# A change to a kernel

A Trainium2 kernel in Tile. Each change is traced through the code before it is run; then its result is given, and at the end why.

## The inputs

From the reference program:

~~~python
D_MODEL = 1024
BATCH = 1
SEQ = 1024
DEPTH = 2
N_A_LAYERS = DEPTH // 2
N_B_LAYERS = DEPTH - N_A_LAYERS
D_FF = 4 * D_MODEL
A_HEADS = 4
A_QK_DIM = D_MODEL // (2 * A_HEADS)
A_V_DIM = D_MODEL // A_HEADS
A_CHUNK = 64
A_Q_COLS = A_HEADS * A_QK_DIM
A_V_COLS = A_HEADS * A_V_DIM
A_IN_COLS = 2 * A_Q_COLS + 2 * A_V_COLS + 2 * A_HEADS
B_HEADS = 8
B_HEAD_DIM = D_MODEL // (2 * B_HEADS)
B_V_DIM = 2 * B_HEAD_DIM
B_Q_COLS = B_HEADS * 2 * B_HEAD_DIM
B_K_COLS = B_HEADS * 2 * B_HEAD_DIM
B_KV_COLS = B_K_COLS + B_HEADS * B_V_DIM
Q_BLOCK = 128
ROPE_THETA = 500000.0
ROPE_DIM = B_HEAD_DIM // 4
NORM_EPS = 1e-6
SUBLN_EPS = 1e-5
kernel_name = "yoco_mlstm_diffattn_hybrid"
~~~

The reference program's inputs, by name, type and shape:

~~~text
x: float32 [1, 1024, 1024]
c: float32 [1, 1024]
positions: int32 [1, 1024]
ada_w: float32 [2, 1024, 6144]
ada_b: float32 [2, 6144]
norm_mix_g: float32 [2, 1024]
norm_mlp_g: float32 [2, 1024]
mlp_w_up: float32 [2, 1024, 4096]
mlp_w_down: float32 [2, 4096, 1024]
mlstm_w_in: float32 [1, 1024, 3080]
mlstm_b_gates: float32 [1, 2, 4]
mlstm_head_g: float32 [1, 1024]
mlstm_w_out: float32 [1, 1024, 1024]
kv_norm_g: float32 [1024]
kv_ada_w: float32 [1024, 2048]
kv_ada_b: float32 [2048]
kv_w: float32 [1024, 2048]
diff_w_q: float32 [1, 1024, 1024]
diff_lambda: float32 [1, 4, 64]
diff_subln_g: float32 [1, 128]
diff_w_out: float32 [1, 1024, 1024]
final_norm_g: float32 [1024]
~~~

## The kernel

This version passes the check below. Parts that the changes do not touch are left out, as marked.

~~~python
import math
from contextlib import ExitStack
import concourse.bass as bass
import concourse.tile as tile
from concourse import mybir
from concourse._compat import with_exitstack
F32 = mybir.dt.float32
F32R = mybir.dt.float32r
I32 = mybir.dt.int32
AF = mybir.ActivationFunctionType
ALU = mybir.AluOpType
AX = mybir.AxisListType
PSUM = bass.MemoryType.PSUM
DRAM = bass.MemoryType.DRAM
P = 128
T = 1024
D = 1024
NB = D // P
HT = 512
AH, DK, DV = 4, 128, 256
VW = DV + 2
NC = T // P
BH, BD, BV = 8, 64, 128
FFG = (6, 6, 5, 5, 5, 5)
AHEAD = 1
WPRI = 300
LN_EXP = "natural_log_exp_and_others"
NG = 2 * AH
EPS = 1e-6
SUB_EPS = 1e-5
LAM_INIT = 0.8 - 0.6 * math.exp(-0.3 * (2 - 1))
BIG = 1e30
V_ADAB, V_KVB, V_NMIX, V_NMLP, V_KVN, V_FIN, V_HEAD, V_SUB, V_FREQ = 0, 96, 112, 128, 144, 152, 160, 168, 169
NVEC = 170
C_ID, C_TRI, C_LO, C_HI, C_LAST, C_ONE, C_CAUS, C_NEG = range(8)
@with_exitstack
def tile_yoco(ctx: ExitStack, tc: tile.TileContext, x, c, pos, cst, vec, bg, lp, ada,
              w_in, w_v0, w_v, w_o, w_mo, w_kv, w_vb, w_q, w_do, w_up, w_dn, out, stop=None):
    nc = tc.nc
    pe, act, dve, sp = nc.tensor, nc.scalar, nc.vector, nc.sync
    cp = ctx.enter_context(tc.tile_pool(name="cp", bufs=1))
    rawp = ctx.enter_context(tc.tile_pool(name="rawp", bufs=3))
    wp = ctx.enter_context(tc.tile_pool(name="wp", bufs=3))
    dr = ctx.enter_context(tc.tile_pool(name="dr", bufs=1, space=DRAM))
    pools = {}
    def gps():
        return pools["g"].tile([P, HT], F32, tag="g", name="gps")
    def nps():
        return pools["n"].tile([P, HT], F32, tag="n", name="nps")
    def ctile(shape, name, dt=F32):
        return cp.tile(shape, dt, tag=name, name=name)
    def f32(ap):
        return ap.bitcast(F32)
    silp = ExitStack()
    sil = silp.enter_context(tc.tile_pool(name="silp", bufs=1, side="right")).tile([P, D], F32, tag="sil", name="sil")
    sp.dma_start(out=sil, in_=c.partition_broadcast(P))
    vc = ctile([P, NVEC], "vc")
    sp.dma_start(out=vc, in_=vec)
    cs = ctile([P, 8, P], "cs")
    ident, one = cs[:, C_ID], cs[:, C_ONE]
    identr = ctile([P, P], "identr", F32R)
    negr = ctile([P, P], "negr", F32R)
    epsc = ctile([P, 1], "epsc")
    dve.memset(epsc, EPS)
    yh = ctile([P, 2, NB, HT], "yh", F32R)
    yl = ctile([P, 2, NB, HT], "yl", F32R)
    acc = [ctile([P, HT], f"acc{h}") for h in range(2)]
    mod = ctile([P, 112], "mod")
    acol = ctile([P, 5, NB], "acol")
    tdr = dr.tile([2, 8, T], F32, tag="tdr", name="tdr")
    xdr = dr.tile([P, 2, NB, HT], F32, tag="xdr", name="xdr")
    kdr = dr.tile([2, 2 * BH, BD, T], F32, tag="kdr", name="kdr")
    qdr = dr.tile([2 * BH, 2, BD, T], F32, tag="qdr", name="qdr")
    odr = dr.tile([2, 6, P, HT], F32, tag="odr", name="odr")
    vdr = dr.tile([BH, P, NC, BV], F32, tag="vdr", name="vdr")
    def silu(dst, src, tmp):
        act.activation(tmp, src, AF.Sigmoid)
        dve.tensor_tensor(out=dst, in0=src, in1=tmp, op=ALU.mult)
    stmp = rawp.tile([P, D], F32, tag="raw", name="stmp")
    silu(sil, sil, stmp)
    with ExitStack() as ph:
        rp = ph.enter_context(tc.tile_pool(name="rp", bufs=1))
        w = T // 16
        pi = rp.tile([P, w], I32, tag="pi", name="pi")
        sp.dma_start(out=pi, in_=pos.rearrange("(c t) -> c t", t=w).partition_broadcast(8))
        ang = rp.tile([P, w], F32, tag="ang", name="ang")
        cos = rp.tile([P, w], F32, tag="cos", name="cos")
        sin = rp.tile([P, w], F32, tag="sin", name="sin")
        dve.tensor_copy(out=ang, in_=pi)
        dve.tensor_scalar(out=ang, in0=ang, scalar1=vc[:, V_FREQ:V_FREQ + 1], scalar2=None, op0=ALU.mult)
        MAGIC = 12582912.0
# ... lines 92 to 109 left out
    def ada_bias(n):
        dve.tensor_tensor(out=mod[:, n - 7:n + 1], in0=mod[:, n - 7:n + 1],
                          in1=vc[:, V_ADAB + n - 7:V_ADAB + n + 1], op=ALU.add)
    def ada_tile(n):
        r = rawp.tile([P, D], F32, tag="raw", name="adar")
        sp.dma_start(out=r, in_=ada[n])
        dve.tensor_tensor_reduce(r, r, sil, 1.0, 0.0, ALU.mult, ALU.add, mod[:, n:n + 1])
    pend = [n for n in range(16, 48)] + [n for n in range(96, 112)] + [n for n in range(48, 96)]
    def bgwork(k=1):
        for _ in range(k):
            if pend:
                n = pend.pop(0)
                ada_tile(n)
                if n % 8 == 7:
                    ada_bias(n)
    def mcol(l, which, nb):
        return mod[:, l * 48 + which * 8 + nb:l * 48 + which * 8 + nb + 1]
    def scale_cols(slot, sc0, g0):
        dve.scalar_tensor_tensor(acol[:, slot, :], mod[:, sc0:sc0 + 8], 1.0, vc[:, g0:g0 + 8], ALU.add, ALU.mult)
    def split(ph, pl, src):
        act.copy(out=ph, in_=src)
        dve.tensor_tensor(out=pl, in0=src, in1=f32(ph), op=ALU.subtract)
    def wload(src, shape, nbg=1):
        with tc.high_priority(offset=WPRI):
            r = rawp.tile(shape, F32, tag="raw", name="wraw")
            sp.dma_start(out=r, in_=src)
            h = wp.tile(shape, F32R, tag="wh", name="wh")
            l = wp.tile(shape, F32R, tag="wl", name="wl")
            split(h, l, r)
        bgwork(nbg)
        return h, l
    def mm3(ps, wh, wl, a, b, first, last):
        pe.matmul(ps, lhsT=wh, rhs=a, start=first, stop=False)
        pe.matmul(ps, lhsT=wh, rhs=b, start=False, stop=False)
        pe.matmul(ps, lhsT=wl, rhs=a, start=False, stop=last)
    def gemm(srcs, nk, ah, al, consume, nbg=1, halves=(0, 1), first=2, merged=False, hooks=None, pre=None,
             after=None, joint=False):
        sizes = [first]
        while sum(sizes) < len(srcs):
            sizes.append(min(2, len(srcs) - sum(sizes)))
        groups = [list(range(sum(sizes[:i]), sum(sizes[:i + 1]))) for i in range(len(sizes))]
        def load(g):
            return [wload(srcs[i], [P, nk, P], nbg(i) if callable(nbg) else nbg) for i in g]
        nxt = pre or load(groups[0])
        for gi, g in enumerate(groups):
            ws, n = nxt, len(g)
            if hooks and gi in hooks:
                hooks[gi]()
            if merged and gi == 0:
                passes = [[(h, i) for h in halves for i in range(n)]]
            else:
                passes = [[(halves[0], i) for i in range(n)]]
                if len(halves) == 1 and gi:
                    passes = [[(halves[0], i)] for i in range(n)]
                elif len(halves) == 2:
                    if gi == 0:
                        passes += [[(halves[1], i) for i in range(min(2, n))]] + [[(halves[1], i)] for i in range(2, n)]
                    else:
                        passes += [[(halves[1], i)] for i in range(n)]
            held = {}
            for pi, cells in enumerate(passes):
                for c in cells:
                    held[c] = gps()
                for k in range(nk):
                    for h, i in cells:
                        mm3(held[h, i], ws[i][0][:, k], ws[i][1][:, k], ah(h, k), al(h, k), k == 0, k == nk - 1)
                    if k == 0 and pi == 0 and gi + 1 < len(groups):
                        nxt = load(groups[gi + 1])
                for h in halves:
                    if joint and gi == 0 and (h, 0) in held and (h, 1) not in held:
                        continue
                    idx = sorted(i for hh, i in held if hh == h)
                    if idx:
                        consume(g[idx[0]], h, [held.pop((h, i)) for i in idx])
                        if after and idx[-1] == n - 1 and (gi, h) in after:
                            after[gi, h]()
    def yhk(half, k):
        return yh[:, half, k]
    def ylk(half, k):
        return yl[:, half, k]
    def token_steps(src, w, consume, nbg=1, hook=None):
        ws = [wload(src[j], [P, 4, w], nbg) for j in range(2)]
        for tb in range(NC):
            ps = gps()[:, :w]
            half, o = tb // 4, (tb % 4) * P
            for k in range(NB):
                wh, wl = ws[k // 4]
                a, b = yh[:, half, k, o:o + P], yl[:, half, k, o:o + P]
                pe.matmul(ps, lhsT=a, rhs=wh[:, k % 4], start=k == 0, stop=False)
                pe.matmul(ps, lhsT=a, rhs=wl[:, k % 4], start=False, stop=False)
                pe.matmul(ps, lhsT=b, rhs=wh[:, k % 4], start=False, stop=k == NB - 1)
                if k % 2:
                    yield
            consume(tb, ps)
            if tb == 3 and hook:
                hook()
    def token_major(*args, **kw):
        for _ in token_steps(*args, **kw):
            pass
    def sumsq(np_, src, half, first):
        if first:
            act.activation(acc[half], src, AF.Square)
        else:
            s = np_.tile([P, HT], F32, tag="s", name="sq")
            act.activation(s, src, AF.Square)
            dve.tensor_tensor(out=acc[half], in0=acc[half], in1=s, op=ALU.add)
    def rstd_of(np_, half, ps=None):
# ... lines 217 to 219 left out
        v = np_.tile([P, HT], F32, tag="s", name="nv")
        q = np_.tile([P, HT], F32, tag="s", name="nq")
        r = np_.tile([P, HT], F32, tag=f"rb{half}", name="rb", bufs=1)
        act.activation(r, ps, AF.Ln, bias=epsc, scale=1.0 / D)
# ... lines 224 to 229 left out
    def modulate1(np_, xt, rb, half, k, a, b, on_act=False):
        z = np_.tile([P, HT], F32, tag="s", name="z")
        dve.tensor_tensor(out=z, in0=xt[:, half, k], in1=rb, op=ALU.mult)
        act.activation(yh[:, half, k], z, AF.Identity, bias=b, scale=a)
        if on_act:
            act.activation(z, z, AF.Identity, bias=b, scale=a)
        else:
            dve.tensor_scalar(out=z, in0=z, scalar1=a, scalar2=b, op0=ALU.mult, op1=ALU.add)
        dve.tensor_tensor(out=yl[:, half, k], in0=z, in1=f32(yh[:, half, k]), op=ALU.subtract)
    def modulate(np_, xt, rb, half, slot, shift):
        for k in range(NB):
            modulate1(np_, xt, rb, half, k, acol[:, slot, k:k + 1], shift(k), k % 2 == 1)
    def rstd_small(lp2, d1, n):
        r = lp2.tile([P, n], F32, tag="r", name="r")
        w2 = lp2.tile([P, n], F32, tag="w2", name="w2")
        act.activation(r, d1, AF.Ln)
        act.activation(r, r, AF.Exp, scale=-0.5)
        dve.tensor_tensor(out=w2, in0=r, in1=r, op=ALU.mult)
        dve.scalar_tensor_tensor(w2, w2, -0.5, d1, ALU.mult, ALU.mult)
        dve.scalar_tensor_tensor(r, w2, 1.5, r, ALU.add, ALU.mult)
        return r
    def load_x(xt, src):
        for half in range(2):
            for k in range(0, NB, 4):
                sp.dma_start(out=xt[:, half, k:k + 4], in_=src[:, half, k:k + 4])
    def finish(xt):
        for half in range(2):
            sp.dma_start(out=out[:, half], in_=xt[:, half])
    start = ExitStack()
    xp = start.enter_context(tc.tile_pool(name="xp", bufs=1, side="right"))
    np_ = start.enter_context(tc.tile_pool(name="np0", bufs=4, side="right"))
    pools["g"] = start.enter_context(tc.tile_pool(name="pg0", bufs=4, space=PSUM))
    pools["n"] = start.enter_context(tc.tile_pool(name="pn0", bufs=2, space=PSUM))
    xt = xp.tile([P, 2, NB, HT], F32, tag="x", name="x")
    with ExitStack() as ph:
        ap0 = ph.enter_context(tc.tile_pool(name="ap0", bufs=8))
        def ada_pair(k):
            for n in (k, 8 + k):
                r = ap0.tile([P, D], F32, tag="r", name="adar")
                sp.dma_start(out=r, in_=ada[n])
                dve.tensor_tensor_reduce(r, r, sil, 1.0, 0.0, ALU.mult, ALU.add, mod[:, n:n + 1])
            dve.tensor_tensor(out=mod[:, k:k + 9:8], in0=mod[:, k:k + 9:8],
                              in1=vc[:, V_ADAB + k:V_ADAB + k + 9:8], op=ALU.add)
            dve.scalar_tensor_tensor(acol[:, 0, k:k + 1], mod[:, 8 + k:9 + k], 1.0, vc[:, V_NMIX + k:V_NMIX + k + 1],
                                     ALU.add, ALU.mult)
        def norm0(half):
            ps = nps()
            for k in range(NB):
                q = np_.tile([P, HT], F32, tag="s", name="sq")
                act.activation(q, xt[:, half, k], AF.Square)
                pe.matmul(ps, lhsT=one, rhs=q, start=k == 0, stop=k == NB - 1)
            return rstd_of(np_, half, ps)
        for k in range(3):
            ada_pair(k)
        for k in range(0, NB, 4):
            sp.dma_start(out=xt[:, 0, k:k + 4], in_=x[:, 0, k:k + 4])
        sp.dma_start(out=cs, in_=cst)
        pre = [wload(w_in[n], [P, NB, P], 0) for n in range(2)]
        for k in range(0, NB, 4):
            sp.dma_start(out=xt[:, 1, k:k + 4], in_=x[:, 1, k:k + 4])
        act.copy(out=identr, in_=ident)
        act.copy(out=negr, in_=cs[:, C_NEG])
# ... lines 292 to 298 left out
    mp = mps.enter_context(tc.tile_pool(name="mp", bufs=1))
    qT = mp.tile([P, AH, T], F32, tag="qT", name="qT")
    kT = mp.tile([P, AH, T], F32, tag="kT", name="kT")
    gt = mp.tile([P, NC, NG], F32, tag="gt", name="gt")
    bgt = mp.tile([P, NG], F32, tag="bgt", name="bgt")
    sp.dma_start(out=bgt, in_=bg.partition_broadcast(P))
    with start:
        def qk_out(g, half, pss):
            for i, ps in enumerate(pss):
                nb = g + i
                if nb < AH:
                    act.copy(out=qT[:, nb, half * HT:half * HT + HT], in_=ps)
                else:
                    act.mul(out=kT[:, nb - AH, half * HT:half * HT + HT], in_=ps, mul=float(DK ** -0.5))
# ... lines 313 to 315 left out
    vp = vps.enter_context(tc.tile_pool(name="vp", bufs=1, side="right"))
    va = vp.tile([P, NC, AH, VW], F32, tag="va", name="va")
    dve.memset(va[:, :, :, DV:], 1.0)
    def transposed(half, psum):
        for vb in range(NB):
            ps = psum(vb)
            h, v0 = vb // 2, (vb % 2) * P
            for q in range(4):
                pe.transpose(ps[:, q * P:(q + 1) * P], va[:, half * 4 + q, h, v0:v0 + P], ident)
            g = vc[:, V_HEAD + vb:V_HEAD + vb + 1]
            act.mul(out=yh[:, half, vb], in_=ps, mul=g)
            dve.scalar_tensor_tensor(yl[:, half, vb], ps, g, f32(yh[:, half, vb]), ALU.mult, ALU.subtract)
    with ExitStack() as ph:
        pools["g"] = ph.enter_context(tc.tile_pool(name="pg1", bufs=3, space=PSUM))
        pm = ph.enter_context(tc.tile_pool(name="pm", bufs=1, space=PSUM))
        def v_out(h):
            off = NG if h == 0 else 0
            def f(tb, ps):
                act.copy(out=va[:, tb, h, 0:DV], in_=ps[:, off:])
                if h == 0:
                    dve.tensor_tensor(out=gt[:, tb], in0=ps[:, 0:NG], in1=bgt, op=ALU.add)
            return f
        token_major(w_v0, DV + NG, v_out(0))
        def small(name):
            return mp.tile([P, NC, AH], F32, tag=name, name=name)
# ... lines 341 to 353 left out
        m, fp, nb0, fe, ml, u, mm, b0, me, wsx, wold, em = [
            small(n) for n in ("m", "fp", "nb0", "fe", "ml", "u", "mm", "b0", "me", "wsx", "wold", "em")]
        def flat(t):
            return t.rearrange("p c h -> p (c h)")
        with ExitStack() as ph1:
            trp = ph1.enter_context(tc.tile_pool(name="tr", bufs=1))
            rows = trp.tile([AH, 3, T], F32, tag="rows", name="rows")
            for j, src in enumerate((ic, lf)):
                for half in range(2):
                    ps = pm.tile([P, HT], F32, tag="mb", name="rps")
# ... lines 364 to 367 left out
            ps = pm.tile([P, HT], F32, tag="mb", name="mps")
# ... lines 369 to 371 left out
        lp2 = ph.enter_context(tc.tile_pool(name="lp2", bufs=2))
        ps = pm.tile([P, HT], F32, tag="mb", name="mps")
        for j, (sel, src) in enumerate(((C_TRI, lf), (C_LO, lf), (C_HI, lf), (C_LAST, m))):
            pe.matmul(ps[:, j * 32:j * 32 + 32], lhsT=cs[:, sel], rhs=flat(src), start=True, stop=True)
        for j, dst in enumerate((fp, nb0, fe, ml)):
            dve.tensor_copy(out=flat(dst), in_=ps[:, j * 32:j * 32 + 32])
        dve.tensor_tensor(out=mm, in0=m, in1=fp, op=ALU.subtract)
# ... lines 379 to 387 left out
        def recurrence(h):
            C = None
            for half in range(2):
# ... lines 391 to 393 left out
                mb = pm.tile([P, 4, P], F32, tag="mb", name="mb")
                for q in range(4):
                    pe.transpose(mb[:, q], mm[:, half * 4 + q, h:h + 1].to_broadcast([P, P]), ident)
                wi = lp2.tile([P, 4, P], F32, tag="wi", name="wi")
                dve.tensor_tensor(out=wi, in0=mb, in1=cs[:, C_CAUS:C_CAUS + 1].to_broadcast([P, 4, P]), op=ALU.add)
                qs = lp2.tile([P, 4, P], F32, tag="qs", name="qs")
# ... lines 400 to 406 left out
                sps = pm.tile([P, 4, P], F32, tag="s", name="sps")
# ... lines 408 to 410 left out
                kps = pm.tile([P, 4, P], F32, tag="k", name="kps")
                for q in range(4):
                    pe.transpose(kps[:, q], kT[:, h, tsl[q]], ident)
                kw = lp2.tile([P, 4, P], F32, tag="kw", name="kw")
                dve.tensor_tensor(out=kw, in0=kps, in1=wsx[:, chs, h].unsqueeze(2).to_broadcast([P, 4, P]), op=ALU.mult)
                ss = lp2.tile([P, 4], F32, tag="ss", name="ss")
                for q in range(4):
                    ch = half * 4 + q
                    ps = pm.tile([P, HT], F32, tag="h", name="hps")[:, :VW]
# ... lines 420 to 422 left out
                    if ch < NC - 1:
                        Cn = lp2.tile([P, VW], F32, tag="C", name="C")
                        st = pm.tile([P, HT], F32, tag="st", name="stps")[:, :VW]
# ... lines 426 to 430 left out
                        C = Cn
                    act.copy(out=va[:, ch, h], in_=ps)
                    jk = lp2.tile([P, DV], F32, tag="jk", name="jk", bufs=1)
                    act.activation(jk, va[:, ch, h, 0:DV], AF.Square, accum_out=ss[:, q:q + 1])
                den = va[:, chs, h, DV]
                d1 = lp2.tile([P, 4], F32, tag="d1", name="d1")
# ... lines 437 to 445 left out
        def o_out(h):
            def f(tb, ps):
                s = lp2.tile([P, DV], F32, tag="os", name="os")
                sig[0] = act.activation(s, ps, AF.Sigmoid)
                dve.tensor_tensor(out=va[:, tb, h, 0:DV], in0=va[:, tb, h, 0:DV], in1=s, op=ALU.mult)
            return f
# ... lines 452 to 456 left out
        for h in range(AH):
            token_major(w_o[h], DV, o_out(h),
                        hook=(lambda: transposed(0, lambda vb: pm.tile([P, HT], F32, tag="mb" if vb % 2 else "s", name="tps")))
# ... lines 460 to 463 left out
    def residual(np_, xt, gcol, norm):
        def f(g, half, pss):
            for i, ps in enumerate(pss):
                nb = g + i
                dve.scalar_tensor_tensor(xt[:, half, nb], ps, gcol(nb), xt[:, half, nb], ALU.mult, ALU.add)
                if norm:
                    sumsq(np_, xt[:, half, nb], half, nb == 0)
        return f
    def mlp_norm(np_, l, xt, slot, half=0):
        def f():
            rb = rstd_of(np_, half)
            modulate(np_, xt, rb, half, slot, lambda k: mcol(l, 3, k))
        return f
    def mlp(np_, l, xt, slot, nbg, hook, before=None):
        mlp_norm(np_, l, xt, slot, 1)()
        with ExitStack() as ph:
            hp = ph.enter_context(tc.tile_pool(name=f"hp{l}", bufs=1))
            hh = hp.tile([P, 2, max(FFG), HT], F32R, tag="hh", name="hh")
            hl = hp.tile([P, 2, max(FFG), HT], F32R, tag="hl", name="hl")
            f0, d0 = 0, 0
            for gi, n in enumerate(FFG):
                def up_out(g, half, pss):
                    for i, ps in enumerate(pss):
                        j = g + i
                        r = np_.tile([P, HT], F32, tag="s", name="r")
                        act.activation(r, ps, AF.Relu)
                        act.activation(hh[:, half, j], r, AF.Square)
                        dve.tensor_tensor(out=r, in0=r, in1=r, op=ALU.mult)
                        dve.tensor_tensor(out=hl[:, half, j], in0=r, in1=f32(hh[:, half, j]), op=ALU.subtract)
# ... lines 493 to 506 left out
    def resident(ph, name):
        xp = ph.enter_context(tc.tile_pool(name="xp" + name, bufs=1))
        np_ = ph.enter_context(tc.tile_pool(name="np" + name, bufs=4))
        pools["g"] = ph.enter_context(tc.tile_pool(name="pg" + name, bufs=4, space=PSUM))
        pools["n"] = ph.enter_context(tc.tile_pool(name="pn" + name, bufs=3, space=PSUM))
        return xp.tile([P, 2, NB, HT], F32, tag="x", name="x"), np_
    l0 = ExitStack()
    xt, np_ = resident(l0, "1")
    def project0(half, hooks):
        gemm([w_mo[n] for n in range(8)], NB, yhk, ylk, residual(np_, xt, lambda nb: mcol(0, 2, nb), True), 0, (half,),
             hooks=hooks)
# ... lines 518 to 530 left out
    def q_norm(half):
        def f():
            kvn[half] = rstd_of(np_, half)
            modulate(np_, xt, kvn[half], half, 3, lambda k: mcol(1, 0, k))
            sp.dma_start(out=xdr[:, half], in_=xt[:, half])
        return f
# ... lines 537 to 546 left out
    scr = rps.enter_context(tc.tile_pool(name="scr", bufs=2, side="right"))
    cos = scr.tile([P, T], F32, tag="cos", name="cos", bufs=1)
    sin = scr.tile([P, T], F32, tag="sin", name="sin", bufs=1)
    for j, t in enumerate((cos, sin)):
        sp.dma_start(out=t, in_=tdr[j].partition_broadcast(16))
    def rope_out(dst, scale):
        def f(g, half, pss):
            tsl = slice(half * HT, half * HT + HT)
            def store(nb, src, sc):
                h = scr.tile([P, HT], F32R, tag="sh", name="sh")
                l = scr.tile([P, HT], F32R, tag="sl", name="sl")
                if sc != 1.0:
                    act.mul(out=h, in_=src, mul=sc)
                    dve.scalar_tensor_tensor(l, src, sc, f32(h), ALU.mult, ALU.subtract)
                else:
                    split(h, l, src)
                for s, t in ((0, h), (1, l)):
                    sp.dma_start(out=dst(s)[:, nb * 8:nb * 8 + 8, tsl], in_=f32(t))
            if g == 0:
                a, b = pss[:2]
                r1 = scr.tile([P, HT], F32, tag="r1", name="r1", bufs=1)
                r2 = scr.tile([P, HT], F32, tag="r2", name="r2", bufs=1)
                t = scr.tile([P, HT], F32, tag="t", name="t", bufs=1)
# ... lines 570 to 583 left out
    def v_store(cc, scr):
        def f(tb, ps):
            v = scr.tile([P, 2, BV], F32, tag="sv", name="sv")
            act.copy(out=v, in_=ps.rearrange("p (h v) -> p h v", h=2))
            for j in range(2):
                sp.dma_start(out=vdr[2 * cc + j, :, tb], in_=v[:, j])
        return f
# ... lines 591 to 593 left out
    def kv_norm(half):
        return lambda: modulate(np_, xt, kvn[half], half, 2, lambda k: mod[:, 96 + k:97 + k])
# ... lines 596 to 602 left out
    gsub = ctile([P, 1], "gsub")
    with ExitStack() as ph:
        lamp = ph.enter_context(tc.tile_pool(name="lamp", bufs=1))
        lpt = lamp.tile([P, 4, BD], F32, tag="lpt", name="lpt")
        sp.dma_start(out=lpt, in_=lp.partition_broadcast(P))
        lam = lamp.tile([P, 2], F32, tag="lam", name="lam")
# ... lines 609 to 615 left out
    with ExitStack() as ph:
        kp = ph.enter_context(tc.tile_pool(name="kp", bufs=2))
        ap_ = ph.enter_context(tc.tile_pool(name="ap", bufs=2))
        psc = ph.enter_context(tc.tile_pool(name="psc", bufs=2, space=PSUM))
        pt = ph.enter_context(tc.tile_pool(name="pt", bufs=3, space=PSUM))
        pools["g"] = ph.enter_context(tc.tile_pool(name="pf", bufs=1, space=PSUM))
        heads, units = {}, {}
        def load(h):
            ka, kb, qs = [], [], []
            for f in range(2):
                g = 2 * h + f
                a = kp.tile([P, T], F32R, tag=f"ka{f}", name="ka")
                b = kp.tile([P, T], F32R, tag=f"kb{f}", name="kb")
                q = kp.tile([P, T], F32R, tag=f"q{f}", name="q")
                sp.dma_start(out=f32(q), in_=qdr[g].rearrange("s d t -> (s d) t"))
                for s, t in ((0, a), (1, b)):
                    for dup in range(2):
                        sp.dma_start(out=f32(t[dup * BD:dup * BD + BD]), in_=kdr[s, g])
                ka.append(a)
                kb.append(b)
                qs.append(q)
            heads[h] = dict(ka=ka, kb=kb, qs=qs)
        def load_v(h):
            v = heads[h]["v"] = kp.tile([P, NC, BV], F32, tag="v", name="v")
            sp.dma_start(out=v, in_=vdr[h])
        def scores(h, qb):
            H = heads[h]
            n = qb + 1
            if qb % 4 == 0:
                H["ls"] = ap_.tile([P, 2, 4], F32, tag="ls", name="ls", bufs=4)
            ls, pp = H["ls"], []
            both = psc.tile([P, 2, HT], F32, tag="sc", name="sc") if n <= 4 else None
            mx = ap_.tile([P, 2], F32, tag="mx", name="mx", bufs=4)
            for f in range(2):
                ps = both[:, f] if n <= 4 else psc.tile([P, T], F32, tag="sc", name="sc")
                lq = H["qs"][f][:, qb * P:qb * P + P]
                for k0 in range(0, n * P, HT):
                    k1 = min(n * P, k0 + HT)
                    last = k1 == n * P
                    pe.matmul(ps[:, k0:k1], lhsT=lq, rhs=H["ka"][f][:, k0:k1], start=True, stop=False)
                    pe.matmul(ps[:, k0:k1], lhsT=lq, rhs=H["kb"][f][:, k0:k1], start=False, stop=not last)
                pe.matmul(ps[:, n * P - P:n * P], lhsT=identr, rhs=negr, start=False, stop=True)
                if n > 4:
                    dve.tensor_reduce(out=mx[:, f:f + 1], in_=ps[:, 0:n * P], axis=AX.X, op=ALU.max, negate=True)
                elif f == 1:
                    dve.tensor_reduce(out=mx, in_=both[:, :, 0:n * P], axis=AX.X, op=ALU.max, negate=True)
                pp.append(ps)
            pf = [ap_.tile([P, T], F32, tag=f"p{f}", name="pf", bufs=AHEAD + 1) for f in range(2)]
            for f in range(2):
                act.activation(pf[f][:, 0:n * P], pp[f][:, 0:n * P], AF.Exp, bias=mx[:, f:f + 1],
                               accum_out=ls[:, f, qb % 4:qb % 4 + 1])
            units[h, qb] = pf, ls
        def combine(h, qb):
            H = heads[h]
            n, j = qb + 1, qb % 4
            (p0, p1), ls = units.pop((h, qb))
            cc = ap_.tile([P, 1], F32, tag="cc", name="cc", bufs=4)
            dve.reciprocal(cc, ls[:, 1, j:j + 1])
            dve.scalar_tensor_tensor(cc, ls[:, 0, j:j + 1], nlam, cc, ALU.mult, ALU.mult)
            dve.scalar_tensor_tensor(p0[:, 0:n * P], p1[:, 0:n * P], cc, p0[:, 0:n * P], ALU.mult, ALU.add)
            at = ap_.tile([P, NC, P], F32, tag="at", name="at")
            for k0 in range(0, n, 4):
                k1 = min(n, k0 + 4)
                ps = pt.tile([P, 4, P], F32, tag="tp", name="tps")
                for k in range(k0, k1):
                    pe.transpose(ps[:, k - k0], p0[:, k * P:k * P + P], ident)
                act.copy(out=at[:, k0:k1], in_=ps[:, 0:k1 - k0])
            units[h, qb] = at, ls
        def values(h, qb):
            H = heads[h]
            n, j = qb + 1, qb % 4
            at, ls = units.pop((h, qb))
            if j == 0:
                H["o"] = ap_.tile([P, 4, BV], F32, tag="o32", name="o32")
                H["ss"] = ap_.tile([P, 4], F32, tag="ss", name="ss", bufs=3)
            ps = pt.tile([P, HT], F32, tag="tp", name="ops")[:, 0:BV]
            for k in range(n):
                pe.matmul(ps, lhsT=at[:, k], rhs=H["v"][:, k], start=k == 0, stop=k == n - 1)
            act.copy(out=H["o"][:, j], in_=ps)
            sq = ap_.tile([P, BV], F32, tag="sq", name="sq")
            act.activation(sq, H["o"][:, j], AF.Square, accum_out=H["ss"][:, j:j + 1])
            return H["o"], H["ss"], ls
        def subnorm(h, half, o32, ss, ls):
            v = ap_.tile([P, 4], F32, tag="v", name="v")
            dve.scalar_tensor_tensor(v, ls[:, 0], SUB_EPS, ls[:, 0], ALU.mult, ALU.mult)
            dve.scalar_tensor_tensor(v, ss, 1.0 / BV, v, ALU.mult, ALU.add)
            r = rstd_small(ap_, v, 4)
            dve.tensor_tensor(out=o32, in0=o32, in1=r.unsqueeze(2).to_broadcast([P, 4, BV]), op=ALU.mult)
            ps = pt.tile([P, HT], F32, tag="tp", name="rps")
            for qb in range(4):
                pe.transpose(ps[:, qb * P:qb * P + P], o32[:, qb], ident)
            if h < 6:
                ot = ap_.tile([P, HT], F32, tag="ot", name="ot")
                act.mul(out=ot, in_=ps, mul=gsub)
                sp.dma_start(out=odr[half, h], in_=ot)
            else:
                act.mul(out=yh[:, half, h], in_=ps, mul=gsub)
                dve.scalar_tensor_tensor(yl[:, half, h], ps, gsub, f32(yh[:, half, h]), ALU.mult, ALU.subtract)
        def reload(half, h):
            ot = ap_.tile([P, HT], F32, tag="ot", name="ot")
            sp.dma_start(out=ot, in_=odr[half, h])
            split(yh[:, half, h], yl[:, half, h], ot)
        def chunks():
            for cc in range(1, 4):
                yield from token_steps(w_vb[cc], 256, v_store(cc, ap_))
        seq = [(h, qb) for h in range(BH) for qb in range(NC)]
        load(0)
        load_v(0)
        for i in range(AHEAD):
            scores(*seq[i])
        norms = []
        filler, done = chunks(), 0
        back = [(half, h) for half in range(2) for h in range(6)]
        for i in range(len(seq) + 2):
            if i < 45:
                goal = 32 * (i + 1) // 13 if i < 13 else 32 + 2 * (i - 12)
                while done < min(goal, 96):
                    next(filler, None)
                    done += 1
            elif i == 45:
                for _ in filler:
                    pass
            if i % 8 == 6 and i < 56:
                load_v(i // 8 + 1)
            if i >= 50 and back:
                reload(*back.pop(0))
            if i < len(seq):
                h, qb = seq[i]
                if qb == 1 and h + 1 < BH:
                    load(h + 1)
                if i + AHEAD < len(seq):
                    scores(*seq[i + AHEAD])
                combine(h, qb)
            while norms:
                subnorm(*norms.pop(0))
            if 0 < i <= len(seq):
                h, qb = seq[i - 1]
                r = values(h, qb)
                if qb % 4 == 3:
                    norms.append((h, qb // 4) + r)
    with ExitStack() as ph:
        xt, np_ = resident(ph, "2")
        load_x(xt, xdr)
        scale_cols(4, 48 + 32, V_NMLP + 8)
        def project1(half, hooks):
            gemm([w_do[n] for n in range(8)], NB, yhk, ylk, residual(np_, xt, lambda nb: mcol(1, 2, nb), True), 0,
                 (half,), hooks=hooks)
        project1(0, None)
# ... lines 764 to 767 left out
        def final(half):
            rb = rstd_of(np_, half)
            for k in range(NB):
                dve.scalar_tensor_tensor(xt[:, half, k], xt[:, half, k], vc[:, V_FIN + k:V_FIN + k + 1], rb,
                                         ALU.mult, ALU.mult)
                sp.dma_start(out=out[:, half, k], in_=xt[:, half, k])
# ... lines 774 to 780 left out
    def cont(v):
        return np.ascontiguousarray(v)
    def station(w):
        n = w.shape[1] // P
        return cont(w.reshape(NB, P, n, P).transpose(2, 1, 0, 3))
    def moving(w, cols):
        n = w.shape[1] // cols
        return cont(w.reshape(2, 4, P, n, cols).transpose(3, 0, 2, 1, 4))
    def col(v):
        return v.reshape(-1, P).T
# ... lines 791 to 795 left out
    cst = np.zeros((P, 8, P), f)
# ... lines 797 to 821 left out
    def rotated(w):
        return w.reshape(D, 2 * BH, 8, 8).transpose(0, 2, 1, 3).reshape(D, D)
# ... lines 824 to 839 left out
_INS = ["x", "c", "pos", "cst", "vec", "bg", "lp", "ada", "w_in", "w_v0", "w_v", "w_o", "w_mo", "w_kv", "w_vb",
        "w_q", "w_do", "w_up", "w_dn"]
_OUT = (P, 2, NB, HT)
def kernel(**inputs):
# ... lines 844 to 849 left out
    for name in _INS:
        v = np.ascontiguousarray(laid[name])
        arrays[f"in_{name}_dram"] = v
        args.append(nc.dram_tensor(f"in_{name}_dram", v.shape, mybir.dt.from_np(v.dtype), kind="ExternalInput").ap())
    args.append(nc.dram_tensor("out_0_dram", _OUT, F32, kind="ExternalOutput").ap())
# ... lines 855 to 860 left out
~~~

## The check

Each version is built for the chip and then run in the instruction-level simulator with its race detector on. The run must end, and the outputs must be finite and agree with the reference within bounds. A version can fail by a data race, a semaphore race, a deadlock, NaN or inf, wrong values, a read of memory that it has not written, or a refusal by the build. The simulator fills memory that was never written with NaN and refuses most reads of bytes that still belong to an earlier tile. Tile gives a tile its slot at its first write; tiles of one tag take their slots in the order in which the code first writes them, while other ready work may be reordered; a deadlock over slots is found when the kernel is built. The race detector takes semaphore waits and drains, with what follows from them, as order. Queue order serves between TensorE's matmuls and transposes, except in the row-tile case below; on another engine it does not order a compute instruction's write after an earlier compute instruction's read, whatever the distance. It also counts as data races, when nothing orders them, two engines on one PSUM bank and 32-partition quadrant, reads included; two matmuls from different row tiles of one tiling mode into one bank and quadrant; and two Pool instructions in which different Q7 cores both read or both write the same 16 partitions, the cores being counted from each operand's start partition. A wait on an engine's compute instruction covers its earlier compute instructions. Most reads of SBUF or PSUM bytes last written under another tensor's name are refused, padding included.

## Change 1, to the kernel above

~~~diff
--- before.py
+++ after.py
@@ -1,5 +1,5 @@
 import math
-from contextlib import ExitStack
+from contextlib import ExitStack, nullcontext
 import concourse.bass as bass
 import concourse.tile as tile
 from concourse import mybir
@@ -22,7 +22,11 @@
 NC = T // P
 BH, BD, BV = 8, 64, 128
 FFG = (6, 6, 5, 5, 5, 5)
-AHEAD = 1
+AHEAD = 2
+OTB = 2
+STEPS = "scnv"
+FULL, PSTEP = 5, 4
+ORDER = {(0, 8): (0, 1, 2, 3, 4, 5, 6, 7), (0, 4): (0, 1, 2, 3), (4, 8): (4, 5, 6, 7)}
 WPRI = 300
 LN_EXP = "natural_log_exp_and_others"
 NG = 2 * AH
@@ -32,7 +36,8 @@
 BIG = 1e30
 V_ADAB, V_KVB, V_NMIX, V_NMLP, V_KVN, V_FIN, V_HEAD, V_SUB, V_FREQ = 0, 96, 112, 128, 144, 152, 160, 168, 169
 NVEC = 170
-C_ID, C_TRI, C_LO, C_HI, C_LAST, C_ONE, C_CAUS, C_NEG = range(8)
+C_ID, C_ONE, C_NEG, C_TRI, C_LO, C_HI, C_LAST, C_CAUS = range(8)
+CK = 3
 @with_exitstack
 def tile_yoco(ctx: ExitStack, tc: tile.TileContext, x, c, pos, cst, vec, bg, lp, ada,
               w_in, w_v0, w_v, w_o, w_mo, w_kv, w_vb, w_q, w_do, w_up, w_dn, out, stop=None):
@@ -56,7 +61,7 @@
     sp.dma_start(out=sil, in_=c.partition_broadcast(P))
     vc = ctile([P, NVEC], "vc")
     sp.dma_start(out=vc, in_=vec)
-    cs = ctile([P, 8, P], "cs")
+    cs = ctile([P, CK, P], "cs")
     ident, one = cs[:, C_ID], cs[:, C_ONE]
     identr = ctile([P, P], "identr", F32R)
     negr = ctile([P, P], "negr", F32R)
@@ -71,7 +76,7 @@
     xdr = dr.tile([P, 2, NB, HT], F32, tag="xdr", name="xdr")
     kdr = dr.tile([2, 2 * BH, BD, T], F32, tag="kdr", name="kdr")
     qdr = dr.tile([2 * BH, 2, BD, T], F32, tag="qdr", name="qdr")
-    odr = dr.tile([2, 6, P, HT], F32, tag="odr", name="odr")
+    odr = dr.tile([2, BH, 2, P, HT], F32, tag="odr", name="odr")
     vdr = dr.tile([BH, P, NC, BV], F32, tag="vdr", name="vdr")
     def silu(dst, src, tmp):
         act.activation(tmp, src, AF.Sigmoid)
@@ -187,7 +192,7 @@
         return yh[:, half, k]
     def ylk(half, k):
         return yl[:, half, k]
-    def token_steps(src, w, consume, nbg=1, hook=None):
+    def token_steps(src, w, consume, nbg=1, hook=None, gate=nullcontext):
         ws = [wload(src[j], [P, 4, w], nbg) for j in range(2)]
         for tb in range(NC):
             ps = gps()[:, :w]
@@ -195,9 +200,10 @@
             for k in range(NB):
                 wh, wl = ws[k // 4]
                 a, b = yh[:, half, k, o:o + P], yl[:, half, k, o:o + P]
-                pe.matmul(ps, lhsT=a, rhs=wh[:, k % 4], start=k == 0, stop=False)
-                pe.matmul(ps, lhsT=a, rhs=wl[:, k % 4], start=False, stop=False)
-                pe.matmul(ps, lhsT=b, rhs=wh[:, k % 4], start=False, stop=k == NB - 1)
+                with gate():
+                    pe.matmul(ps, lhsT=a, rhs=wh[:, k % 4], start=k == 0, stop=False)
+                    pe.matmul(ps, lhsT=a, rhs=wl[:, k % 4], start=False, stop=False)
+                    pe.matmul(ps, lhsT=b, rhs=wh[:, k % 4], start=False, stop=k == NB - 1)
                 if k % 2:
                     yield
             consume(tb, ps)
@@ -283,7 +289,7 @@
             ada_pair(k)
         for k in range(0, NB, 4):
             sp.dma_start(out=xt[:, 0, k:k + 4], in_=x[:, 0, k:k + 4])
-        sp.dma_start(out=cs, in_=cst)
+        sp.dma_start(out=cs, in_=cst[:, 0:CK])
         pre = [wload(w_in[n], [P, NB, P], 0) for n in range(2)]
         for k in range(0, NB, 4):
             sp.dma_start(out=xt[:, 1, k:k + 4], in_=x[:, 1, k:k + 4])
@@ -302,6 +308,8 @@
     gt = mp.tile([P, NC, NG], F32, tag="gt", name="gt")
     bgt = mp.tile([P, NG], F32, tag="bgt", name="bgt")
     sp.dma_start(out=bgt, in_=bg.partition_broadcast(P))
+    cm = mp.tile([P, 8 - CK, P], F32, tag="cm", name="cm")
+    sp.dma_start(out=cm, in_=cst[:, CK:])
     with start:
         def qk_out(g, half, pss):
             for i, ps in enumerate(pss):
@@ -372,7 +380,7 @@
         lp2 = ph.enter_context(tc.tile_pool(name="lp2", bufs=2))
         ps = pm.tile([P, HT], F32, tag="mb", name="mps")
         for j, (sel, src) in enumerate(((C_TRI, lf), (C_LO, lf), (C_HI, lf), (C_LAST, m))):
-            pe.matmul(ps[:, j * 32:j * 32 + 32], lhsT=cs[:, sel], rhs=flat(src), start=True, stop=True)
+            pe.matmul(ps[:, j * 32:j * 32 + 32], lhsT=cm[:, sel - CK], rhs=flat(src), start=True, stop=True)
         for j, dst in enumerate((fp, nb0, fe, ml)):
             dve.tensor_copy(out=flat(dst), in_=ps[:, j * 32:j * 32 + 32])
         dve.tensor_tensor(out=mm, in0=m, in1=fp, op=ALU.subtract)
@@ -395,7 +403,7 @@
                 for q in range(4):
                     pe.transpose(mb[:, q], mm[:, half * 4 + q, h:h + 1].to_broadcast([P, P]), ident)
                 wi = lp2.tile([P, 4, P], F32, tag="wi", name="wi")
-                dve.tensor_tensor(out=wi, in0=mb, in1=cs[:, C_CAUS:C_CAUS + 1].to_broadcast([P, 4, P]), op=ALU.add)
+                dve.tensor_tensor(out=wi, in0=mb, in1=cm[:, C_CAUS - CK:C_CAUS - CK + 1].to_broadcast([P, 4, P]), op=ALU.add)
                 qs = lp2.tile([P, 4, P], F32, tag="qs", name="qs")
                 for q in range(4):
                     ch = half * 4 + q
@@ -617,33 +625,34 @@
         kp = ph.enter_context(tc.tile_pool(name="kp", bufs=2))
         ap_ = ph.enter_context(tc.tile_pool(name="ap", bufs=2))
         psc = ph.enter_context(tc.tile_pool(name="psc", bufs=2, space=PSUM))
-        pt = ph.enter_context(tc.tile_pool(name="pt", bufs=3, space=PSUM))
-        pools["g"] = ph.enter_context(tc.tile_pool(name="pf", bufs=1, space=PSUM))
-        heads, units = {}, {}
-        def load(h):
+        pt = ph.enter_context(tc.tile_pool(name="pt", bufs=2, space=PSUM))
+        pools["g"] = ph.enter_context(tc.tile_pool(name="pf", bufs=2, space=PSUM))
+        heads, units, lead = {}, {}, [None]
+        def load(h, b0, b1):
             ka, kb, qs = [], [], []
+            qt, kt = slice(b0 * P, b1 * P), slice(0, b1 * P)
             for f in range(2):
                 g = 2 * h + f
                 a = kp.tile([P, T], F32R, tag=f"ka{f}", name="ka")
                 b = kp.tile([P, T], F32R, tag=f"kb{f}", name="kb")
                 q = kp.tile([P, T], F32R, tag=f"q{f}", name="q")
-                sp.dma_start(out=f32(q), in_=qdr[g].rearrange("s d t -> (s d) t"))
+                sp.dma_start(out=f32(q[:, qt]), in_=qdr[g, :, :, qt].rearrange("s d t -> (s d) t"))
                 for s, t in ((0, a), (1, b)):
                     for dup in range(2):
-                        sp.dma_start(out=f32(t[dup * BD:dup * BD + BD]), in_=kdr[s, g])
+                        sp.dma_start(out=f32(t[dup * BD:dup * BD + BD, kt]), in_=kdr[s, g, :, kt])
                 ka.append(a)
                 kb.append(b)
                 qs.append(q)
             heads[h] = dict(ka=ka, kb=kb, qs=qs)
-        def load_v(h):
-            v = heads[h]["v"] = kp.tile([P, NC, BV], F32, tag="v", name="v")
-            sp.dma_start(out=v, in_=vdr[h])
+        def load_v(h, b0, b1):
+            heads[h]["v"] = kp.tile([P, NC, BV], F32, tag="v", name="v")
+            sp.dma_start(out=heads[h]["v"][:, 0:b1], in_=vdr[h, :, 0:b1])
         def scores(h, qb):
             H = heads[h]
             n = qb + 1
-            if qb % 4 == 0:
-                H["ls"] = ap_.tile([P, 2, 4], F32, tag="ls", name="ls", bufs=4)
-            ls, pp = H["ls"], []
+            if ("ls", qb // 4) not in H:
+                H["ls", qb // 4] = ap_.tile([P, 2, 4], F32, tag="ls", name="ls", bufs=6)
+            ls, pp = H["ls", qb // 4], []
             both = psc.tile([P, 2, HT], F32, tag="sc", name="sc") if n <= 4 else None
             mx = ap_.tile([P, 2], F32, tag="mx", name="mx", bufs=4)
             for f in range(2):
@@ -652,7 +661,7 @@
                 for k0 in range(0, n * P, HT):
                     k1 = min(n * P, k0 + HT)
                     last = k1 == n * P
-                    pe.matmul(ps[:, k0:k1], lhsT=lq, rhs=H["ka"][f][:, k0:k1], start=True, stop=False)
+                    lead[0] = pe.matmul(ps[:, k0:k1], lhsT=lq, rhs=H["ka"][f][:, k0:k1], start=True, stop=False)
                     pe.matmul(ps[:, k0:k1], lhsT=lq, rhs=H["kb"][f][:, k0:k1], start=False, stop=not last)
                 pe.matmul(ps[:, n * P - P:n * P], lhsT=identr, rhs=negr, start=False, stop=True)
                 if n > 4:
@@ -660,7 +669,7 @@
                 elif f == 1:
                     dve.tensor_reduce(out=mx, in_=both[:, :, 0:n * P], axis=AX.X, op=ALU.max, negate=True)
                 pp.append(ps)
-            pf = [ap_.tile([P, T], F32, tag=f"p{f}", name="pf", bufs=AHEAD + 1) for f in range(2)]
+            pf = [ap_.tile([P, T], F32, tag=f"p{f}", name="pf", bufs=AHEAD + 1 - f * (AHEAD - 1)) for f in range(2)]
             for f in range(2):
                 act.activation(pf[f][:, 0:n * P], pp[f][:, 0:n * P], AF.Exp, bias=mx[:, f:f + 1],
                                accum_out=ls[:, f, qb % 4:qb % 4 + 1])
@@ -685,17 +694,19 @@
             H = heads[h]
             n, j = qb + 1, qb % 4
             at, ls = units.pop((h, qb))
-            if j == 0:
-                H["o"] = ap_.tile([P, 4, BV], F32, tag="o32", name="o32")
-                H["ss"] = ap_.tile([P, 4], F32, tag="ss", name="ss", bufs=3)
-            ps = pt.tile([P, HT], F32, tag="tp", name="ops")[:, 0:BV]
+            if ("o", qb // 4) not in H:
+                H["o", qb // 4] = ap_.tile([P, 4, BV], F32, tag="o32", name="o32", bufs=3), ap_.tile(
+                    [P, 4], F32, tag="ss", name="ss", bufs=4), []
+            o32, ss, seen = H["o", qb // 4]
+            ps = gps()[:, 0:BV]
             for k in range(n):
                 pe.matmul(ps, lhsT=at[:, k], rhs=H["v"][:, k], start=k == 0, stop=k == n - 1)
-            act.copy(out=H["o"][:, j], in_=ps)
+            act.copy(out=o32[:, j], in_=ps)
             sq = ap_.tile([P, BV], F32, tag="sq", name="sq")
-            act.activation(sq, H["o"][:, j], AF.Square, accum_out=H["ss"][:, j:j + 1])
-            return H["o"], H["ss"], ls
-        def subnorm(h, half, o32, ss, ls):
+            act.activation(sq, o32[:, j], AF.Square, accum_out=ss[:, j:j + 1])
+            seen.append(qb)
+            return (o32, ss, ls) if len(seen) == 4 else None
+        def subnorm(direct, h, half, o32, ss, ls):
             v = ap_.tile([P, 4], F32, tag="v", name="v")
             dve.scalar_tensor_tensor(v, ls[:, 0], SUB_EPS, ls[:, 0], ALU.mult, ALU.mult)
             dve.scalar_tensor_tensor(v, ss, 1.0 / BV, v, ALU.mult, ALU.add)
@@ -704,55 +715,109 @@
             ps = pt.tile([P, HT], F32, tag="tp", name="rps")
             for qb in range(4):
                 pe.transpose(ps[:, qb * P:qb * P + P], o32[:, qb], ident)
-            if h < 6:
-                ot = ap_.tile([P, HT], F32, tag="ot", name="ot")
-                act.mul(out=ot, in_=ps, mul=gsub)
-                sp.dma_start(out=odr[half, h], in_=ot)
-            else:
+            if direct:
                 act.mul(out=yh[:, half, h], in_=ps, mul=gsub)
                 dve.scalar_tensor_tensor(yl[:, half, h], ps, gsub, f32(yh[:, half, h]), ALU.mult, ALU.subtract)
+                return
+            oh = ap_.tile([P, HT], F32R, tag="ot", name="oh", bufs=OTB)
+            ol = ap_.tile([P, HT], F32R, tag="ot", name="ol", bufs=OTB)
+            act.mul(out=oh, in_=ps, mul=gsub)
+            dve.scalar_tensor_tensor(ol, ps, gsub, f32(oh), ALU.mult, ALU.subtract)
+            for j, t in enumerate((oh, ol)):
+                sp.dma_start(out=odr[half, h, j], in_=f32(t))
         def reload(half, h):
-            ot = ap_.tile([P, HT], F32, tag="ot", name="ot")
-            sp.dma_start(out=ot, in_=odr[half, h])
-            split(yh[:, half, h], yl[:, half, h], ot)
+            for j, t in enumerate((yh, yl)):
+                sp.dma_start(out=f32(t[:, half, h]), in_=odr[half, h, j])
         def chunks():
             for cc in range(1, 4):
                 yield from token_steps(w_vb[cc], 256, v_store(cc, ap_))
-        seq = [(h, qb) for h in range(BH) for qb in range(NC)]
-        load(0)
-        load_v(0)
+        def project_a():
+            nxt = wload(w_do[0], [P, NB, P], 0)
+            for nb in range(NB):
+                wh, wl = nxt
+                xs = ap_.tile([P, HT], F32, tag="ot", name="xs", bufs=OTB)
+                sp.dma_start(out=xs, in_=xdr[:, 0, nb])
+                ps = gps()
+                for k in range(NB):
+                    mm3(ps, wh[:, k], wl[:, k], yhk(0, k), ylk(0, k), k == 0, k == NB - 1)
+                    if k == 0 and nb + 1 < NB:
+                        nxt = wload(w_do[nb + 1], [P, NB, P], 0)
+                    yield
+                dve.scalar_tensor_tensor(xs, ps, mcol(1, 2, nb), xs, ALU.mult, ALU.add)
+                sp.dma_start(out=xdr[:, 0, nb], in_=xs)
+                if nb == 0:
+                    act.activation(acc[0], xs, AF.Square)
+                else:
+                    s = ap_.tile([P, HT], F32, tag="ot", name="xq", bufs=OTB)
+                    act.activation(s, xs, AF.Square)
+                    dve.tensor_tensor(out=acc[0], in0=acc[0], in1=s, op=ALU.add)
+        jobs = [(h, 0, NC) for h in range(FULL)]
+        jobs += [(h, q0, q0 + 4) for q0 in (0, 4) for h in range(FULL, BH)]
+        seq = [(h, qb) for h, q0, q1 in jobs for qb in ORDER[q0, q1]]
+        load_at, v_at, due, n = {}, {}, [(0, 0)], 0
+        for j, (h, q0, q1) in enumerate(jobs[1:]):
+            ln = jobs[j][2] - jobs[j][1]
+            load_at[n + 1] = (h, q0, q1)
+            v_at[n + ln - 2] = (h, q0, q1)
+            if h >= 2 and due[-1][1] < (h // 2 - 1) * 32 + q1 * 4:
+                due.append((n + ln - 2, (h // 2 - 1) * 32 + q1 * 4))
+            n += ln
+        def goal(i):
+            for (i0, g0), (i1, g1) in zip(due, due[1:]):
+                if i0 <= i <= i1:
+                    return g0 + (g1 - g0) * (i - i0) // (i1 - i0)
+            return due[-1][1]
+        load(*jobs[0])
+        load_v(*jobs[0])
         for i in range(AHEAD):
             scores(*seq[i])
-        norms = []
-        filler, done = chunks(), 0
-        back = [(half, h) for half in range(2) for h in range(6)]
+        norms, back, begun = [], ([], []), []
+        fill, proj, done = chunks(), project_a(), 0
+        ready = (80, 96)
         for i in range(len(seq) + 2):
-            if i < 45:
-                goal = 32 * (i + 1) // 13 if i < 13 else 32 + 2 * (i - 12)
-                while done < min(goal, 96):
-                    next(filler, None)
-                    done += 1
-            elif i == 45:
-                for _ in filler:
-                    pass
-            if i % 8 == 6 and i < 56:
-                load_v(i // 8 + 1)
-            if i >= 50 and back:
-                reload(*back.pop(0))
-            if i < len(seq):
-                h, qb = seq[i]
-                if qb == 1 and h + 1 < BH:
-                    load(h + 1)
+            while done < goal(i):
+                next(fill, None)
+                done += 1
+                if done == ready[1]:
+                    for _ in fill:
+                        pass
+            if i in v_at:
+                load_v(*v_at[i])
+            for half in range(2):
+                if back[half] and done >= ready[half]:
+                    reload(*back[half].pop(0))
+            if i in load_at:
+                load(*load_at[i])
+            def do_scores():
                 if i + AHEAD < len(seq):
                     scores(*seq[i + AHEAD])
-                combine(h, qb)
-            while norms:
-                subnorm(*norms.pop(0))
-            if 0 < i <= len(seq):
-                h, qb = seq[i - 1]
-                r = values(h, qb)
-                if qb % 4 == 3:
-                    norms.append((h, qb // 4) + r)
+            def do_combine():
+                if i < len(seq):
+                    combine(*seq[i])
+            def do_norms():
+                while norms:
+                    nrm = norms.pop(0)
+                    direct = done >= ready[nrm[1]]
+                    subnorm(direct, *nrm)
+                    if not direct:
+                        back[nrm[1]].append((nrm[1], nrm[0]))
+                    if nrm[0] == BH - 1 and nrm[1] == 0:
+                        begun.append(i)
+            def do_values():
+                if 0 < i <= len(seq):
+                    h, qb = seq[i - 1]
+                    r = values(h, qb)
+                    if r:
+                        norms.append((h, qb // 4) + r)
+            for step in STEPS:
+                dict(s=do_scores, c=do_combine, n=do_norms, v=do_values)[step]()
+            if begun and i > begun[0] and not back[0]:
+                for _ in range(PSTEP):
+                    next(proj, None)
+        while back[1]:
+            reload(*back[1].pop(0))
+        for _ in proj:
+            pass
     with ExitStack() as ph:
         xt, np_ = resident(ph, "2")
         load_x(xt, xdr)
@@ -760,7 +825,6 @@
         def project1(half, hooks):
             gemm([w_do[n] for n in range(8)], NB, yhk, ylk, residual(np_, xt, lambda nb: mcol(1, 2, nb), True), 0,
                  (half,), hooks=hooks)
-        project1(0, None)
         project1(1, {1: mlp_norm(np_, 1, xt, 4)} if stop != 3 else None)
         if stop == 3:
             finish(xt)
~~~

### Trace

1. The diff, hunk by hunk.
   - Import: `nullcontext`.
   - Constants: `AHEAD` 1 to 2; new `OTB`, `STEPS`, `FULL`, `PSTEP`, `ORDER`; the `C_*` indices are renumbered, `CK = 3`.
   - `cs` shrinks to three blocks; the other five go to `cm` in pool `mp`, with two readers moved.
   - `odr` becomes [2, 8, 2, P, 512].
   - `token_steps` takes `gate`, by default a null context.
   - Attention pools: `pt` 3 to 2 buffers, `pf` 1 to 2. `load` and `load_v` take block ranges. `ls`, `o32`, `ss` are keyed by half.
   - `pf` tiles: tag `p0` 3 slots, `p1` 2.
   - `subnorm` stores split pairs or writes `yh`/`yl`; `reload` is plain DMA.
   - New `project_a`, `jobs`, `load_at`, `v_at`, `due`, `goal` and a new main loop.
   - `project1(0, None)` goes.

2. Constants. `ident`, `one` and `negr` use blocks 0 to 2, loaded by `cst[:, 0:CK]`. `C_TRI` to `C_CAUS` are 3 to 7, so `sel - CK` runs 0 to 3 and the mask column is `cm[:, 4]`. The DMA `cst[:, CK:]` writes all five before either printed reader. The host fill of `cst` is in left-out lines of `_layout`; nothing printed contradicts it.

3. PSUM. A `sc` tile is 1024 fp32, 4 KiB, two banks; two of them take 4. `pt` takes 2 and `pf` 2, in all 8, as many as there are. `values` now uses `gps()`, shared with the filler's accumulator and `project_a`'s. Can a filler group left open between yields starve `values`? It holds one slot for a while; `values` has the other.

4. `p1` with 2 slots. With `STEPS = "scnv"`, `scores(i+2)` is written before `combine(i)`, and its `p1` slot is that of unit i. The Exp for f = 1 waits for unit i's `scalar_tensor_tensor`. That instruction needs unit i's Exp and `cc`, none of which depends on unit i+2, so ready work can go ahead of the waiting write. No cycle appears.

5. Jobs by hand. Heads 0 to 4 occupy positions 0–39; (5,0,4) 40–43, (6,0,4) 44–47, (7,0,4) 48–51, then (5,4,8) 52–55, (6,4,8) 56–59, (7,4,8) 60–63. `load(5,4,8)` replaces `heads[5]` at i = 49; `values(5,3)` ran at i = 44, and the upper half uses other keys. Its `load_v` is at i = 50, its first `scores` at i = 50 after the load, its first `values` at 53. K, Q and V slots (2 each) are released in time: the load two jobs later comes at n+1, after the old job's last scores, and `load_v` at n+2 or n+6, after its last `values` at n.

6. Who writes `vdr` before each `load_v`? Chunk cc writes heads 2cc and 2cc+1 by `sp.dma_start(out=vdr[2 * cc + j, :, tb], in_=v[:, j])` in `consume(tb, ps)`. In `token_steps`, `if k % 2: yield` sits inside the k loop and `consume` after it. There are 4 yields per tb and 32 per chunk. The fourth yield of a tb suspends at k = 7, before `consume`; the consume is run by the following `next`.

7. `due` by hand. j = 1: n = 8, ln = 8, h = 2, giving (14, 32) and `v_at[14] = (2, 0, 8)`. j = 3: n = 24, h = 4, giving (30, 64). j = 5: n = 40, ln = 4, h = 6, giving (42, 80). j = 8: n = 52, giving (54, 96). At i = 14 the first pair matches: `g0 + (g1 - g0) * (i - i0) // (i1 - i0)` = 0 + 32·14//14 = 32.

8. The loop `while done < goal(i)` therefore stops at i = 14 with exactly 32 calls of `next(fill, None)`. The first call reaches tb 0, k = 1; the fourth tb 0, k = 7; the fifth runs `consume(0)`; the 32nd stops at tb 7, k = 7. `consume(7)` has not been run. The next statements are `if i in v_at: load_v(*v_at[i])`, that is `heads[h]["v"][:, 0:b1], in_=vdr[h, :, 0:b1]` with h = 2, b1 = 8. It reads `vdr[2, :, 7]`, whose only store is traced at i = 15.

9. Could something else have written those bytes or ordered the read later? Chunk 0 writes heads 0 and 1 only; `vdr` has its own tag in a one-buffer pool. Tile derives order from accesses as traced, so the later store is held as a write after this read, not the reverse. The old loop had 36 steps done at i = 14, so its call 33 had issued that store. The flush `if done == ready[1]` covers only step 96. The same off-by-one recurs at i = 30 (64 steps, head 4, tb 7) and i = 42 (80 steps, `vdr[6, :, 3]`).

10. Consequence: block 7 of head 2's `v` holds memory never written, NaN in the simulator. `values(2, 7)` at i = 24 multiplies it into its sums, so NaN would follow if the read itself is not what is reported.

11. The remaining places. `reload` of half 0 starts at 80 steps, when the last tb 3 matmuls of the filler are traced, so `yh` is overwritten behind its readers. Half 1 starts at 96. `oh`/`ol` and `xs`/`xq` share two `ot` slots; norms after `project_a` starts are direct and take no `ot`. `project_a` reads `xdr[:, 0]`, stored in `q_norm`, writes it back before `load_x`, and fills `acc[0]`, which replaces `project1(0, None)`; the `f32(t)` DMA into `yh` moves values already rounded by `act.mul`. None of these closes badly.

12. Weighing: the early read of `vdr[2, :, 7]` is fixed by generator arithmetic and holds on every schedule. It is met at i = 14, ahead of anything else suspected. The forecast is a read of never-written DRAM, with NaN in the outputs as the other name the same fault could get.

Verdict before the run: it reads memory that it has not written, or goes out of bounds (chance of passing: 4 in 100).

### Result

The version produced NaN or inf.

~~~text
NonfiniteError: vdr_89 has 16384 nan elements, 12.5%
~~~

## Trying a fix

Step 8 found it, with steps 6 and 9. In `vdr_89`, 16384 = 128·128 is block 7 alone, 12.5% of the 131072 elements that `load_v(2, 0, 8)` reads. The cure is one further `next` past each goal, covering all three `due` places.

~~~diff
--- before.py
+++ after.py
@@ -776,5 +776,5 @@
         ready = (80, 96)
         for i in range(len(seq) + 2):
-            while done < goal(i):
+            while done < goal(i) + 1:
                 next(fill, None)
                 done += 1
~~~

Calls 33, 65 and 81 now trace the missing stores before `load_v` at i = 14, 30 and 42; the flush at step 96 still completes the last. Call 97 meets an exhausted generator with a default. The thresholds 80 and 96 are still first met at i = 42 and 54, so reload order stays. No tile or slot is added. The main risk is a fault in the new attention tail that the early stop hid. Chance of passing: 86 in 100.

The patched version passed the check.

The run confirms that one step beyond each goal is enough at all three loads; it was not run on a chip. The patch cures the fault, since the stores now come before the reads, and keeps the whole change. The filler steps are spread as before, except that one already runs at i = 0. The margin rests on the yield pattern of `token_steps`; moving the last yield of each tb behind `consume(tb, ps)` would mend it there, untested. A yield added after it, with the four kept, would make five per tb and break the goals.

## Why change 1 failed

The deciding rule is that Tile derives order from accesses as traced, so a read traced before the only write of its bytes stays before it. A step count protects a load only if the counted steps include the store.

Before the change the lead of four steps over 32 at i = 14 supplied that. A chip would be harmed too: it would load whatever DRAM held there (not run).

The trace in hindsight. The forecast had the fault right, and steps 6 to 9 decided it; the verdict named the unwritten read, while the result came under NaN or inf. Recounted, the numbers hold: `due` (14, 32), (30, 64), (42, 80), (54, 96); old `goal` 36; `values(2, 7)` at i = 24. The run reported the NaN in `vdr` itself, where step 12 placed it "in the outputs". The message names no head: head 2 is likely, being first, while head 4 at i = 30 would give the same count. The pass of the patched version bears out steps 3 and 4, which found no deadlock, and agrees with step 11. Step 2 leaned on the left-out fill of `cst` and said so; the pass agrees with that too.

To carry over. When a schedule counts steps of a generator to decide when its result may be loaded, check whether the last counted `yield` comes before or after the store. Slack in an older count can hide the missing step.
